# A change to a kernel

A Trainium2 kernel in raw Bass. Each change is traced through the code before it is run; then its result is given, and at the end why.

## The inputs

From the reference program:

~~~python
D_MODEL = 1024
BATCH = 1
SEQ = 128
DEPTH = 2
DEC_BATCH = 1
DEC_SEQ = 256
PAST_LEN = 128
GRID_W = 64
N_MIX = (DEPTH + 1) // 2
N_CONV = DEPTH // 2
MLA_HEADS = 8
MLA_NOPE = 64
MLA_ROPE = 32
MLA_V = 64
Q_LORA = 384
KV_LORA = 256
ROPE_BASE = 10000.0
Q_BLOCK = 128
RET_HEADS = 8
RET_DK = 64
RET_DV = 64
RET_CHUNK = 128
EVEN_SPLITS = (Q_LORA, KV_LORA, MLA_ROPE, RET_HEADS * RET_DK, RET_HEADS * RET_DK,
               RET_HEADS * RET_DV, RET_HEADS * RET_DV)
IN_EVEN = sum(EVEN_SPLITS)
MIX_WIDTH = MLA_HEADS * MLA_V + RET_HEADS * RET_DV
CONV_W = 3
D_FF = 2816
N_EXPERTS = 8
TOP_K = 2
D_FF_EXPERT = 2816
ALPHA = (2.0 * DEPTH) ** 0.25
BETA = (8.0 * DEPTH) ** -0.25
kernel_name = 'hybrid_mla_retention_shortconv_diffusion_step'
~~~

The reference program's inputs, by name, type and shape:

~~~text
x_prompt: float32 [1, 128, 1024]
x_sample: float32 [1, 256, 1024]
c: float32 [1, 1024]
cache_ckv: float32 [1, 1, 128, 256]
cache_kpe: float32 [1, 1, 128, 32]
state_ret_fwd: float32 [1, 1, 8, 64, 64]
state_ret_bwd: float32 [1, 1, 8, 64, 64]
c_ctx: float32 [1024]
w_mod: float32 [2, 1024, 6144]
b_mod: float32 [2, 6144]
ln_g: float32 [2, 2, 1024]
ln_b: float32 [2, 2, 1024]
w_in_mix: float32 [1, 1024, 2720]
q_a_gain: float32 [1, 384]
kv_a_gain: float32 [1, 256]
w_q_b: float32 [1, 384, 768]
w_kv_b: float32 [1, 256, 1024]
ret_decay_fwd: float32 [1, 8]
ret_decay_bwd: float32 [1, 8]
w_out_mix: float32 [1, 1024, 1024]
w_in_conv: float32 [1, 1024, 3072]
conv_w: float32 [1, 3, 1024]
w_out_conv: float32 [1, 1024, 1024]
ffn_gate: float32 [1, 1024, 2816]
ffn_up: float32 [1, 1024, 2816]
ffn_down: float32 [1, 2816, 1024]
router_w: float32 [1, 1024, 8]
router_b: float32 [1, 8]
exp_gate: float32 [1, 8, 1024, 2816]
exp_up: float32 [1, 8, 1024, 2816]
exp_down: float32 [1, 8, 2816, 1024]
~~~

## The kernel

This version passes the check below. Parts that the changes do not touch are left out, as marked.

~~~python
from contextlib import ExitStack
import numpy as np
import concourse.bass as bass
from concourse import mybir
from concourse.bass import ds
F32 = mybir.dt.float32
F32R = mybir.dt.float32r
I32 = mybir.dt.int32
ALU = mybir.AluOpType
ACT = mybir.ActivationFunctionType
AX = mybir.AxisListType.X
P = 128
D = 1024
KD = D // P
TILES = 3
T_ALL = TILES * P
PAST = 128
Q_LORA, KV_LORA, ROPE, NOPE, HEADS, DV = 384, 256, 32, 64, 8, 64
HD = HEADS * DV
KQ, KKV = Q_LORA // P, KV_LORA // P
IN_EVEN = Q_LORA + KV_LORA + ROPE + 4 * HD
FF = 2816
N_EXP = 8
# ... lines 24 to 28 left out
C_Q, C_KV, C_PE = 0, Q_LORA, Q_LORA + KV_LORA
C_RQ = C_PE + ROPE
C_RK, C_RV, C_RG = C_RQ + HD, C_RQ + 2 * HD, C_RQ + 3 * HD
PROJ_CHUNKS = [(0, C_RQ // 2), (C_RQ // 2, C_RQ // 2), (C_RQ, 512), (C_RK, 512), (C_RV, 512), (C_RG, 512)]
RET_CHUNKS = range(2, 6)
UNIT = 2048
RAW = 3
SPLIT = 3
AHEAD = 2
PAIR = 256
PAIRS = FF // PAIR
PHASE_PAIRS = [range(0, 6), range(6, PAIRS)]
PHASE_DOWN = [[2] * len(p) for p in PHASE_PAIRS]
WIDE = 2 * PAIR
CHUNK_PAIRS = [(0, 1), (2, 3), (4, 5), (6, 7), (8, 9), (10,)]
# ... lines 44 to 50 stand in the diff
MOD_IN_PROJ = [6, 7]
MOD_AFTER_PROJ = [8, 9]
# ... lines 53 to 61 left out
GATES = (4, 5, 10, 11, 16, 17)
MOD_POSTS = [sum(2 if MOD_CHUNKS[g][1] % 3 == 2 else 1 for g in MOD_ORDER[:i]) for i in range(len(MOD_ORDER) + 1)]
GATE_PLACE = [MOD_ORDER.index(g) for g in (4, 10, 16, 22)]
def _stream():
    out, at = [], {}
    def add(name, n, key=None):
        at[name if key is None else (name, key)] = len(out)
        out.extend((name, key, i) for i in range(n))
# ... lines 70 to 95 left out
    add("out1", 4)
    return out, at
# ... lines 98 to 104 stand in the diff
    return U_MOE + u
R_COND, R_QG, R_CONVW, R_BMOD = 0, 16, 19, 43
def _constants():
    i = np.arange(P, dtype=np.float32)
    row, col = i[:, None], i[None, :]
    parts = {}
# ... lines 111 to 140 left out
    at, cols = 0, {}
    for k, v in parts.items():
        cols[k] = (at, at + v.shape[1])
# ... lines 144 to 148 left out
def weight_unit(w, n, expert=None):
    def halves(mat, c0, width, k0, nk):
        half = (nk + 1) // 2
        src = mat.rearrange("(k p) n -> p k n", p=P)
        return [(b - a, src[:, k0 + a:k0 + b, c0:c0 + width]) for a, b in ((0, half), (half, nk))]
    def rows(mat, k0):
        src = mat.rearrange("(k p) n -> p k n", p=P)
        return [(1, src[:, k0 + a:k0 + a + 1, :]) for a in (0, 1)]
    def ffn(gate, up, down, i):
        for phase in (0, 1):
            pairs, downs = PHASE_PAIRS[phase], PHASE_DOWN[phase]
            if i < 2 * len(pairs):
                chunk = CHUNK_PAIRS[PHASE_CHUNKS[phase][i // 4]]
                c, k0 = chunk[0] * PAIR, 4 * (i % 2)
                if len(chunk) == 2:
                    return halves((gate, up)[i % 4 // 2], c, WIDE, k0, 4)
                return [(4, m.rearrange("(k p) n -> p k n", p=P)[:, k0:k0 + 4, c:c + PAIR]) for m in (gate, up)]
            i -= 2 * len(pairs)
            if i < len(downs):
# ... lines 168 to 174 stand in the diff
        return halves(w["w_mod"][layer], (2 * v + half) * 512, 512, 4 * i, 4)
    if name == "proj":
        c0, width = PROJ_CHUNKS[key[0]]
# ... lines 178 to 184 left out
    if name == "ffn":
        return ffn(w["ffn_gate"][0], w["ffn_up"][0], w["ffn_down"][0], key)
    if name == "conv":
# ... lines 188 to 194 stand in the diff
    return slice(0, first), slice(first, words)
def build(nc, t, outs):
    ctx = ExitStack()
    with ctx:
        sems = {}
        def sem(name):
            if name not in sems:
                sems[name] = ctx.enter_context(nc.semaphore(name))
            return sems[name]
        KB = 1024
        base = nc.sbuf_base
        base += (-base) % 64
        arena_bytes = nc.sbuf_usable_end - base - 256
        ctx.enter_context(nc.sbuf_tensor("arena", [P, (arena_bytes - 64) // 4], F32))
        at = [base + 64]
# ... lines 210 to 214 left out
        def place(name, shape, dtype, where, offset=0):
            return nc.alloc_sbuf_tensor_at(name, shape, dtype, offset=where + offset)
# ... lines 217 to 224 left out
        R_H, R_G, R_P, R_Y = region(24 * KB), region(24 * KB), region(36 * KB), region(12 * KB)
        R_S = region(9 * KB)
# ... lines 227 to 230 left out
        R_COND_T = region(4 * KB)
# ... lines 232 to 245 left out
        ident = cst("ident")
# ... lines 247 to 249 left out
        qnT = [place(f"qnT_{x}", [P, KQ, T_ALL], F32R, R_P, ret_cols + o * tile_bytes) for x, o in (("hi", 1), ("lo", 2))]
# ... lines 251 to 280 left out
        gT = [place(f"gT_{x}", [P, KD, T_ALL], F32R, R_G, o * KB) for x, o in (("hi", 0), ("lo", 12))]
# ... lines 282 to 285 left out
        m4_mid = [place(f"m4_mid_{x}", [P, 512], F32R, R_P, o * tile_bytes) for x, o in (("hi", 2), ("lo", 1))]
# ... lines 287 to 295 left out
        Y = place("Y", [P, TILES, D], F32, R_Y)
# ... lines 297 to 300 left out
        g_rows = place("g_rows", [P, D], F32, R_S, 4608)
# ... lines 302 to 305 left out
        y_dram = nc.dram_tensor("y_rows", [N_EXP * T_ALL, D], F32).ap()
        E = place("E", [P, 2, 3 * P], F32, R_Y, 6 * KB)
        ET = place("ET", [P, 2, 3 * P], F32, R_Y, 9 * KB)
        ckv_c = place("ckv_c", [P, KV_LORA], F32, R_S, 0)
# ... lines 310 to 317 stand in the diff
        ln_rows_late = place("ln_rows_late", [P, 2, D], F32, R_P, 27 * KB)
        posm = own("posm", [P, TILES, N_EXP + 1])
        wt = own("wt", [P, 2, TILES])
        y_at = own("y_at", [P, 2, TILES], I32)
        row_at = own("row_at", [P, 1], I32)
# ... lines 323 to 329 left out
        ps = ctx.enter_context(nc.psum_tensor("ps", [P, 8, 512], F32))
        block = ctx.enter_context(nc.Block())
        def val(k, per, e):
            return k if e is None else e * per + k
# ... lines 334 to 347 stand in the diff
            done = [0]
            def upto(n, ahead=AHEAD):
                while done[0] < min(n + ahead + 1, U_MOE + AHEAD + 1):
# ... lines 351 to 353 left out
        class Routed:
# ... lines 355 to 358 left out
                self.behind = [eng.alloc_register(f"{name}_{what}") for what in ("tiles", "parts")]
# ... lines 360 to 371 left out
            def by_tiles(self, e, expert):
# ... lines 373 to 382 left out
                with nc.body(f"{name}_more{e}", valid_engines=[self.kind]):
# ... lines 384 to 386 left out
                    with eng.Else():
                        expert(3, e, tiles0, parts0)
                        self.add(3)
                    eng.nop()
# ... lines 391 to 404 stand in the diff
        def product3(out, a, b, start, stop):
# ... lines 406 to 415 stand in the diff
            return m4_last[MOD_LAST.index(g)][:, :] if g in MOD_LAST else m4[:, :]
# ... lines 417 to 419 left out
        @block.sync
        def _(sp):
# ... lines 422 to 429 stand in the diff
                sp.dma_start(vec_rows[at:at + n, part, :], src).then_inc(sem(name), 16)
            rows(0, 8, 0, t["c_ctx"].rearrange("(r n) -> r n", n=P), "cond_in")
            rows(8, 8, 0, t["c"].rearrange("b (r n) -> (b r) n", n=P), "cond_in")
            sp.dma_start(const[:, :], t["const"]).then_inc(sem("const_in"), 16)
# ... lines 434 to 439 left out
            rows(80, 32, 1, t["ln_b"].rearrange("l s (r n) -> (l s r) n", n=P))
# ... lines 441 to 447 stand in the diff
                dst = outs[0][0] if i == 0 else outs[1][0, (i - 1) * P:i * P, :]
                sp.dma_start(dst, X[:, i, :]).then_inc(sem("y_stored"), 16)
            sp.wait_ge(sem("y_stored"), 16 * TILES)
# ... lines 451 to 456 left out
        def _(pool):
# ... lines 458 to 462 left out
            def get(dst, src, name):
                pool.dma_start(dst, src).then_inc(sem(name), 16)
            pool.wait_ge(sem("w_used"), 3)
            get(X[:, 0, :], t["x_prompt"][0], "x_in")
            get(X[:, 1:3, :], t["x_sample"][0].rearrange("(t p) d -> p t d", p=P), "x_in")
            pool.wait_ge(sem("w_used"), 2 * len(MOD_FIRST))
# ... lines 469 to 507 left out
            for k in range(4):
# ... lines 509 to 511 left out
                elif k == 3:
                    pool.wait_ge(sem("h_landed"), 16)
                    for e in range(1, N_EXP):
# ... lines 515 to 521 stand in the diff
                        pool.wait_ge(sem("by_lo"), KD)
                for j, name in enumerate(("ln_g", "ln_b")):
                    get((ln_rows, ln_rows, ln_rows_late, last_rows)[k][:, j, :], t[name][layer, sub].unsqueeze(0).broadcast_to([P, D]), "ln_rows_in")
# ... lines 525 to 538 left out
                        pool.wait_ge(sem("ln_rows_in"), 32 * (k + 1))
# ... lines 540 to 551 left out
        def _(pe):
            mm = nc.tensor.matmul
            pending = []
            def mod_products(g, halves=(0, 1)):
# ... lines 556 to 560 left out
                for half in halves:
                    w = Weights(pe, AT["mod", g] + half)
                    for k in range(4):
                        kc, cols = 4 * half + k, slice(k * 512, (k + 1) * 512)
# ... lines 565 to 895 left out
            def down(src, widths, unit, acc, tiles, first, last_phase, ready, e=None, by_tile=False, between=lambda: None):
# ... lines 897 to 918 left out
                for i in range(tiles):
                    at = k
# ... lines 921 to 947 left out
            for _ in down(mixT, [2] * 4, lambda j: U_OUT0 + j, all_banks, TILES, True, True, ready_mix, by_tile=True,
                          between=lambda: turn_x(1, (0,))):
                pass
            turn_x(1, (1,))
            def ffn(src, unit, tiles, e, before_unit=lambda u: None, before_tile=lambda u, i: None,
# ... lines 953 to 959 stand in the diff
                    pe.wait_ge(sem("prod_ready"), val(chunks0 + min(c // 2, CHUNKS - 1) + 1, per_chunk, e))
                    cols = c % 2 * PAIR
                    prev = c - 1 if tiles == 3 else c - 2
                    if e is None and c == PHASE_PAIRS[1][0]:
                        pe.wait_ge(sem("post_done"), MOD_POSTS[MOD_ORDER.index(MOD_IN_FFN[30])])
                    if pairs0 + prev >= 0 and prev >= 0:
                        pe.wait_ge(sem("pT_lo"), val(pairs0 + prev + 1, per, e))
                    for i in range(tiles):
                        b = (7 if i == 2 else 6) if tiles == 3 else 6 + c % 2
                        o = (i % 2) * PAIR
                        for j in (0, 1):
                            last = nc.tensor.transpose(ps[:, b, o + j * P:o + (j + 1) * P], prod[i][:, cols + j * P:cols + (j + 1) * P], ident)
                    last.then_inc(sem("pT_turned"), 1)
# ... lines 973 to 979 left out
                            pe.wait_ge(sem("sg_ready"), val(chunks0 + c, per_chunk, e))
# ... lines 981 to 1013 left out
                        pe.wait_ge(sem("prod_ready"), val(chunks0 + c + 1, per_chunk, e))
                    def ready(k):
                        if k % 2 == 0:
                            pe.wait_ge(sem("pT_lo"), val(pairs0 + pairs[0] + k // 2 + 1, per, e))
# ... lines 1018 to 1033 left out
                    pe.wait_ge(sem("pT_lo"), len(PHASE_PAIRS[0]) if u < 20 else PAIRS)
# ... lines 1035 to 1103 left out
            def gather(g, bank):
                pe.wait_ge(sem("sel_ready"), g + 1)
                for half in (0, 1):
                    cols = slice(half * 512, half * 512 + 512)
# ... lines 1108 to 1111 left out
                    last.then_inc(sem("g_out"), 1)
            def next_rows(g, bank):
                pe.wait_ge(sem("sel_ready"), g + 1)
                for i in range(TILES):
                    last = mm(ps[:, bank, 0:1], sel[:, i, :].bitcast(F32), cst("token")[:, i:i + 1],
                              start=i == 0, stop=i == TILES - 1)
                last.then_inc(sem("g_out"), 2)
            def turn_rows(g, bank, rows):
                for half in (0, 1):
                    pe.wait_ge(sem("g_in"), g * 2 + 2)
                    for k in range(4):
                        kc = 4 * half + k
                        last = nc.tensor.transpose(ps[:, bank + half, k * P:(k + 1) * P],
                                                   rows[:, kc * P:(kc + 1) * P], ident)
                    last.then_inc(sem("g_turned"), 1)
            gather(0, 4)
            mod_post(MOD_LAST[1], (0,))
            turn_rows(0, 4, g_rows)
            mod_post(MOD_LAST[1], (1,))
            pe.wait_ge(sem("counts_ready"), 1)
# ... lines 1132 to 1138 stand in the diff
                    if e:
                        pe.wait_ge(sem("y_staged"), tiles0)
                    for s in range(1, tiles):
                        g = tiles0 + s
                        gather(g, bank)
# ... lines 1144 to 1171 stand in the diff
        def _(act):
            split = splitter(lambda n: act_split(act, n))
# ... lines 1174 to 1178 left out
            def mod_copy(g):
                act.wait_ge(sem("w_used"), AT["mod", g] + 2)
                dst = gate_parts(g)[0] if g in GATES else mod_sums(g)
                nc.scalar.copy(dst, ps[:, 6, :]).then_inc(sem("m4_ready"), 1)
# ... lines 1183 to 1187 left out
            def modulate(norm, shift, scale, dst=None):
                for n in range(2 * TILES):
                    i, half = n // 2, n % 2
                    done = 2 * TILES * norm + n
                    cols = slice(i * P, (i + 1) * P)
# ... lines 1193 to 1225 left out
                act.wait_ge(sem("w_used"), n + 1)
# ... lines 1227 to 1263 left out
                    act.wait_ge(sem("w_used"), done + 1)
# ... lines 1265 to 1287 left out
                    act.wait_ge(sem("w_used"), AT["proj", (RET_CHUNKS[chunk], half)] + 1)
# ... lines 1289 to 1344 left out
            for i in range(TILES):
                act.wait_ge(sem("ret_out"), i + 1)
                nc.scalar.copy(mix[1][:, i, :], ps[:, 3 + i, :]).then_inc(sem("ret_in"), 1)
            def mix_hi(chunks):
                for k in chunks:
                    act.wait_ge(sem("mix_turned"), k + 1)
                    nc.scalar.copy(mixT[0][:, k, :], ps[:, 6 + k % 2, 0:T_ALL]).then_inc(sem("mixT_hi"), 1)
# ... lines 1352 to 1358 left out
            act.wait_ge(sem("folded"), 1)
            modulate(1, 2, 3)
# ... lines 1361 to 1367 stand in the diff
                    for i in range(tiles):
                        b = (7 if i == 2 else 6) if tiles == 3 else 6 + c % 2
                        o = (i % 2) * PAIR
                        last = nc.scalar.copy(prodT[0][:, k:k + 2, i * P:(i + 1) * P],
                                              ps[:, b, o:o + PAIR].rearrange("p (j n) -> p j n", j=2))
                    last.then_inc(sem("pT_hi"), 1)
                u = 0
                for phase in (0, 1):
                    waiting = []
                    for c in PHASE_CHUNKS[phase]:
                        wide = len(CHUNK_PAIRS[c]) == 2
                        for q in range(4 if wide else 2):
                            splits(u)
                            u += 1
                            if waiting:
                                hidden_hi(waiting.pop(0))
                            if q == 1:
                                act.wait_ge(sem("w_used"), val(unit(u - 1) + 1, FFN_UNITS, e))
                                n = WIDE if wide else PAIR
                                for i in range(tiles):
                                    last = nc.scalar.activation(prod[i][:, 0:n], ps[:, i, 0:n], ACT.Silu)
                                last.then_inc(sem("sg_ready"), 1)
                        waiting = list(CHUNK_PAIRS[c])
                    for d_ in range(len(PHASE_DOWN[phase])):
                        splits(u)
                        u += 1
                        if waiting:
                            hidden_hi(waiting.pop(0))
                    after_phase(phase, u)
            def dense_phase(phase, u):
                if phase == 0:
                    act.wait_ge(sem("w_used"), dense_unit(u - 1) + 1)
# ... lines 1400 to 1422 left out
                            act.wait_ge(sem("w_used"), unit + 1)
# ... lines 1424 to 1450 left out
            def rows_in(g, bank, rows):
                for half in (0, 1):
                    act.wait_ge(sem("g_out"), g * 2 + (half + 1))
                    nc.scalar.copy(rows[:, 512 * half:512 * half + 512], ps[:, bank + half, :]).then_inc(sem("g_in"), 1)
            def gathered_hi(g, bank, s):
                for half in (0, 1):
                    act.wait_ge(sem("g_turned"), g * 2 + (half + 1))
                    nc.scalar.copy(gT[0][:, 4 * half:4 * half + 4, s * P:(s + 1) * P],
                                   ps[:, bank + half, :].rearrange("p (k n) -> p k n", k=4)).then_inc(sem("g_hi"), 1)
            rows_in(0, 4, g_rows)
            gathered_hi(0, 4, 0)
            act.wait_ge(sem("h_landed"), 16)
            act.wait_ge(sem("y_filled"), 16 * N_EXP)
# ... lines 1464 to 1502 stand in the diff
        def _(dve):
            split = splitter(lambda n: dve_split(dve, n))
# ... lines 1505 to 1512 left out
            def gate_lo(g):
                if g not in low_part_done:
                    hi, lo = gate_parts(g)
                    dve.wait_ge(sem("m4_ready"), MOD_ORDER.index(g) + 1)
                    tt(lo, ps[:, 6, :], hi.bitcast(F32), ALU.subtract).then_inc(sem("m4_lo"), 1)
                    low_part_done.add(g)
            def mod_out(g, conds=(0, 1)):
                layer, v, half = MOD_CHUNKS[g]
                posts = MOD_POSTS[MOD_ORDER.index(g)]
                if v % 3 == 2:
# ... lines 1523 to 1526 left out
                    for cond in conds:
                        dve.wait_ge(sem("post_ready"), posts + cond + 1)
                        cols = slice(half * 512, half * 512 + 512)
                        bias = gate_bias_mid if g in MOD_MID else gate_bias_last if g in MOD_LAST else gate_bias
                        bank = 7 - cond if g in GATES else 7
                        tt(gate_bc[:, cond, cols], ps[:, bank, :], bias[:, cols], ALU.add).then_inc(sem("post_done"), 1)
                else:
# ... lines 1534 to 1536 left out
                    src = ps[:, 7, 0:8].rearrange("p (k c) -> p k c", c=2)
# ... lines 1538 to 1560 left out
                dve.wait_ge(sem("ln_rows_in"), 32 * (k + 1))
                tt(X[:, i, :], X[:, i, :], rows[:, 0, :], ALU.mult).then_inc(sem("x_scaled"), 1)
                dve.wait_ge(sem("x_scaled"), TILES * k + i + 1)
                tt(X[:, i, :], X[:, i, :], rows[:, 1, :], ALU.add).then_inc(sem("x_full"), 1)
# ... lines 1565 to 1578 left out
                        dve.wait_ge(sem("x_full"), TILES * (k - 1) + i + 1)
# ... lines 1580 to 1589 left out
                        dve.wait_ge(sem("ln_rows_in"), 32 * (k + 1))
# ... lines 1591 to 1619 left out
                        dve.wait_ge(sem("w_used"), last_unit + 1)
# ... lines 1621 to 1821 left out
            def mix_lo(chunks):
                for k in chunks:
                    dve.wait_ge(sem("mixT_hi"), k + 1)
                    tt(mixT[1][:, k, :], ps[:, 6 + k % 2, 0:T_ALL], mixT[0][:, k, :].bitcast(F32), ALU.subtract).then_inc(sem("mixT_ready"), 1)
# ... lines 1826 to 1833 left out
            acc = lambda i: ps[:, 2 * i:2 * i + 2, :]
            layer_norm(0, acc, sums_ready(0, U_OUT0 + 3))
# ... lines 1836 to 1842 stand in the diff
                    for i in range(tiles):
                        b = (7 if i == 2 else 6) if tiles == 3 else 6 + c % 2
                        o = (i % 2) * PAIR
                        last = tt(prodT[1][:, k:k + 2, i * P:(i + 1) * P],
                                  ps[:, b, o:o + PAIR].rearrange("p (j n) -> p j n", j=2),
                                  prodT[0][:, k:k + 2, i * P:(i + 1) * P].bitcast(F32), ALU.subtract)
                    last.then_inc(sem("pT_lo"), 1)
                u = 0
                for phase in (0, 1):
                    waiting = []
                    for c in PHASE_CHUNKS[phase]:
                        wide = len(CHUNK_PAIRS[c]) == 2
                        for _ in range(4 if wide else 2):
                            splits(u)
                            u += 1
                            if waiting:
                                hidden_lo(waiting.pop(0))
                        waiting = list(CHUNK_PAIRS[c])
                        dve.wait_ge(sem("sg_ready"), val(chunks0 + c + 1, per_chunk, e))
                        dve.wait_ge(sem("w_used"), val(unit(u - 1) + 1, FFN_UNITS, e))
                        for i in range(tiles):
                            up = ps[:, tiles + i, :] if wide else ps[:, i, PAIR:2 * PAIR]
                            n = WIDE if wide else PAIR
                            last = tt(prod[i][:, 0:n], prod[i][:, 0:n], up, ALU.mult)
                        last.then_inc(sem("prod_ready"), 1)
# ... lines 1868 to 1875 left out
                    dve.wait_ge(sem("w_used"), dense_unit(u - 1) + 1)
# ... lines 1877 to 1880 left out
                    dve.wait_ge(sem("x_full"), TILES)
# ... lines 1882 to 1921 left out
                                dve.wait_ge(sem("w_used"), unit + 1)
# ... lines 1923 to 1937 left out
                                dve.wait_ge(sem("w_used"), unit + 1)
# ... lines 1939 to 1990 left out
            def select(g, s, column):
                for i in range(TILES):
                    last = ts(sel[:, i, :], cst("iota"), float(s * P), posm[:, i, column], ALU.add, ALU.is_equal)
                last.then_inc(sem("sel_ready"), 1)
            def gathered_lo(g, bank, s):
                for half in (0, 1):
                    cols = slice(s * P, (s + 1) * P)
                    dve.wait_ge(sem("g_hi"), g * 2 + (half + 1))
                    tt(gT[1][:, 4 * half:4 * half + 4, cols], ps[:, bank + half, :].rearrange("p (k n) -> p k n", k=4),
                       gT[0][:, 4 * half:4 * half + 4, cols].bitcast(F32), ALU.subtract).then_inc(sem("g_lo"), 1)
# ... lines 2001 to 2013 left out
            dve.nop().then_inc(sem("y_at_ready"), 1)
            mod_out(MOD_LAST[1])
            gathered_lo(0, 4, 0)
# ... lines 2017 to 2061 stand in the diff
                chain(ts(y, y, wt[:, 0, i:i + 1], None, ALU.mult))
                chain(stt(y, y_two[:, i, :], wt[:, 1, i:i + 1], y, ALU.mult, ALU.add))
            layer_norm(3, lambda i: Y[:, i, :].rearrange("p (a n) -> p a n", a=2), combined)
# ... lines 2065 to 2085 left out
~~~

## The check

Each version is built for the chip and then run in the instruction-level simulator with its race detector on. The run must end, and the outputs must be finite and agree with the reference within bounds. A version can fail by a data race, a semaphore race, a deadlock, NaN or inf, wrong values, a read of memory that it has not written, or a refusal by the build. The simulator fills memory that was never written with NaN and refuses most reads of bytes that still belong to an earlier tile.

## Change 1, to the kernel above

~~~diff
--- before.py
+++ after.py
@@ -44,7 +44,30 @@
 PHASE_CHUNKS = [range(0, 3), range(3, 6)]
 CHUNKS = len(CHUNK_PAIRS)
 FFN_UNITS = 3 * PAIRS
-GATHER_AT = FFN_UNITS - 5
+EXP_CHUNKS = [(0, 1024), (1024, 896), (1920, 896)]
+EXP_GROUPS = [(2, 2, 2, 2), (1, 2, 2, 2), (2, 2, 2, 1)]
+EXP_ORDER = [(kind, c, i) for kind, c, part in
+             (("gate", 0, range(4)), ("up", 0, range(4)), ("gate", 1, range(4)), ("down", 0, range(4)), ("up", 1, range(4)),
+              ("gate", 2, range(4)), ("down", 1, range(2)), ("up", 2, range(4)), ("down", 1, range(2, 4)),
+              ("down", 2, range(4))) for i in part]
+EXP_UNITS = len(EXP_ORDER)
+EXP_BLOCKS = FF // P
+GROUPS = 4 * len(EXP_CHUNKS)
+def exp_at(kind, c, i=3):
+    return EXP_ORDER.index((kind, c, i))
+TURN_AT = {exp_at("gate", c + 1, i): [4 * c + i] for c in (0, 1) for i in range(4)}
+TURN_AT |= {exp_at("down", 1, 2): [8, 9], exp_at("down", 1, 3): [10, 11]}
+ROWS_AT, TURN_ROWS_AT = exp_at("up", 2, 0), EXP_UNITS - 3
+def group_blocks(g):
+    sizes = EXP_GROUPS[g // 4]
+    return sum(sizes[:g % 4]), sizes[g % 4]
+def turns_at(u, tiles):
+    groups = TURN_AT.get(u, [])
+    if tiles > 1 and u == exp_at("down", 1, 2):
+        return []
+    return TURN_AT[u - 1] + groups if tiles > 1 and u == exp_at("down", 1, 3) else groups
+def flat_banks(ps, base, first, n):
+    return ps.rearrange("p b n -> p (b n)")[:, 512 * base + first:512 * base + first + n]
 COUNT_AT = 8
 MOD_CHUNKS = [(layer, v, h) for layer in (0, 1) for v in range(6) for h in (0, 1)]
 MOD_FIRST = [0, 1, 2, 3]
@@ -98,7 +121,7 @@
 STREAM, AT = _stream()
 U_MOE = len(STREAM)
 U_KV, U_QA, U_QB, U_OUT0, U_OUT1 = (AT[x] for x in ("kv", "qa", "qb", "out0", "out1"))
-assert FFN_UNITS % RAW == 0 and FFN_UNITS % SPLIT == 0
+assert EXP_UNITS % RAW == 0 and EXP_UNITS % SPLIT == 0
 def dense_unit(u):
     return AT["ffn", u]
 def expert_unit(u):
@@ -168,7 +191,16 @@
                 return rows(down, 2 * pairs[0] + 2 * i)
             i -= len(downs)
     if n >= U_MOE:
-        return ffn(w["exp_gate"][0][expert], w["exp_up"][0][expert], w["exp_down"][0][expert], n - U_MOE)
+        kind, c, i = EXP_ORDER[(n - U_MOE) % EXP_UNITS]
+        c0, width = EXP_CHUNKS[c]
+        src = w[f"exp_{kind}"][0][expert].rearrange("(k p) n -> p k n", p=P)
+        if kind != "down":
+            return [(1, src[:, 2 * i + j:2 * i + j + 1, c0:c0 + width]) for j in (0, 1)]
+        first, blocks = group_blocks(4 * c + i)
+        first += c0 // P
+        if blocks == 2:
+            return [(1, src[:, first + j:first + j + 1, :]) for j in (0, 1)]
+        return [(1, src[:, first:first + 1, 512 * j:512 * j + 512]) for j in (0, 1)]
     name, key, i = STREAM[n]
     if name == "mod":
         layer, v, half = MOD_CHUNKS[key]
@@ -188,7 +220,11 @@
         return halves(w["w_in_conv"][0], (1, 2, 0)[key[1]] * D + key[0] * 256, 256, 0, KD)
     return rows(w["w_out_mix" if name == "out0" else "w_out_conv"][0], 2 * i)
 def unit_parts(n):
-    name, key, _ = STREAM[n] if n < U_MOE else ("moe", None, 0)
+    if n >= U_MOE:
+        kind, c, i = EXP_ORDER[(n - U_MOE) % EXP_UNITS]
+        half = EXP_CHUNKS[c][1] if kind != "down" else D // 2 * group_blocks(4 * c + i)[1]
+        return slice(0, half), slice(half, 2 * half)
+    name, key, _ = STREAM[n]
     first, words = {"qa": (2 * HD, KQ * HD), "qb": (2 * HEADS * ROPE, KQ * HEADS * ROPE)}.get(name, (UNIT // 2, UNIT))
     if name == "proj":
         first, words = (c * PROJ_CHUNKS[key[0]][1] for c in (2, 4))
@@ -310,8 +346,10 @@
         kv_gain = place("kv_gain", [P, KV_LORA], F32, R_S, 1 * KB)
         junk = place("junk", [P, Q_LORA], F32, R_G, 3 * KB)
         prod_dense = place("prod_dense", [P, 3, WIDE], F32, R_G, 18 * KB)
-        prod_exp = place("prod_exp", [P, 2, WIDE], F32, R_S)
-        prod_exp_more = place("prod_exp_more", [P, 1, WIDE], F32, R_COND_T, 1536)
+        prod_one = place("prod_one", [P, 1, D], F32, R_S)
+        prod_more = place("prod_more", [P, TILES, D], F32, R_P, 24 * KB)
+        oneT = [place(f"oneT_{x}", [P, EXP_BLOCKS, P], F32R, R_P, o * KB) for x, o in (("hi", 0), ("lo", 11))]
+        moreT = [place(f"moreT_{x}", [P, 8, T_ALL], F32R, R_P, o * KB) for x, o in (("hi", 0), ("lo", 12))]
         sel = place("sel", [P, TILES, P], F32R, R_COND_T)
         ret_s = place("ret_s", [P, 2, 4, P], F32, R_S)
         rank_tab = place("rank_tab", [P, 2, P], F32, R_P, 26 * KB)
@@ -334,14 +372,14 @@
         def act_split(act, n, e=None):
             s = n % SPLIT
             if n >= SPLIT:
-                act.wait_ge(sem("w_used"), val(n - SPLIT + 1, FFN_UNITS, e))
+                act.wait_ge(sem("w_used"), val(n - SPLIT + 1, EXP_UNITS, e))
             for part, cols in enumerate(unit_parts(n)):
-                act.wait_ge(sem(f"raw_landed{n % RAW}_{part}"), val(16 * (n // RAW + 1), 16 * FFN_UNITS // RAW, e))
+                act.wait_ge(sem(f"raw_landed{n % RAW}_{part}"), val(16 * (n // RAW + 1), 16 * EXP_UNITS // RAW, e))
                 nc.scalar.copy(w_hi[:, s, cols], raw[:, n % RAW, cols]).then_inc(sem("w_hi_ready"), 1)
         def dve_split(dve, n, e=None):
             s = n % SPLIT
             for part, cols in enumerate(unit_parts(n)):
-                dve.wait_ge(sem("w_hi_ready"), val(2 * n + part + 1, 2 * FFN_UNITS, e))
+                dve.wait_ge(sem("w_hi_ready"), val(2 * n + part + 1, 2 * EXP_UNITS, e))
                 nc.vector.tensor_tensor(w_lo[:, s, cols], raw[:, n % RAW, cols], w_hi[:, s, cols].bitcast(F32),
                                         ALU.subtract).then_inc(sem("w_ready"), 1)
         def splitter(one):
@@ -391,14 +429,14 @@
                     eng.br(f"{name}_next{e}")
                 nc.switch_bb(f"{name}_next{e}")
         def split_in_loop(eng, one, u, e):
-            if u + AHEAD < FFN_UNITS:
+            if u + AHEAD < EXP_UNITS:
                 if u:
                     one(eng, U_MOE + u + AHEAD, e)
             elif e < N_EXP - 1:
                 one(eng, U_MOE + u + AHEAD, e)
         class Weights:
             def __init__(self, pe, n, e=None):
-                pe.wait_ge(sem("w_ready"), val(2 * n + 2, 2 * FFN_UNITS, e))
+                pe.wait_ge(sem("w_ready"), val(2 * n + 2, 2 * EXP_UNITS, e))
                 self.hi, self.lo = w_hi[:, n % SPLIT, :], w_lo[:, n % SPLIT, :]
             def used(self, ins):
                 ins.then_inc(sem("w_used"), 1)
@@ -406,10 +444,12 @@
             nc.tensor.matmul(out, a[0], b[0], start=start, stop=False)
             nc.tensor.matmul(out, a[0], b[1], start=False, stop=False)
             return nc.tensor.matmul(out, a[1], b[0], start=False, stop=stop)
-        def hidden(e):
-            if e is None:
-                return [prod_dense[:, i, :] for i in range(TILES)]
-            return [prod_exp[:, 0, :], prod_exp[:, 1, :], prod_exp_more[:, 0, :]]
+        def hidden(tiles):
+            return (prod_one, oneT) if tiles == 1 else (prod_more, moreT)
+        def hidden_block(tiles, c, block):
+            return block + (EXP_CHUNKS[c][0] // P if tiles == 1 else 0)
+        def turn_place(tiles, g, i):
+            return (7 if i == 2 else 6) if tiles == 3 else 6 + g % 2, (i % 2) * PAIR
         def mod_sums(g):
             if g in MOD_MID:
                 return proj[:, 2, 0:HD]
@@ -422,8 +462,9 @@
             def load(n, e=None):
                 for (nk, src), (part, cols) in zip(weight_unit(t, n, e), enumerate(unit_parts(n))):
                     if n >= RAW:
-                        parts = part + 1 if cols.stop <= unit_parts(n - RAW)[part].stop else 2
-                        sp.wait_ge(sem("w_ready"), val(2 * (n - RAW) + parts, 2 * FFN_UNITS, e))
+                        prev = unit_parts(n - RAW + (EXP_UNITS if e and n - RAW < U_MOE else 0))
+                        parts = part + 1 if cols.stop <= prev[part].stop else 2
+                        sp.wait_ge(sem("w_ready"), val(2 * (n - RAW) + parts, 2 * EXP_UNITS, e))
                     dst = raw[:, n % RAW, cols].rearrange("p (k n) -> p k n", k=nk)
                     sp.dma_start(dst, src).then_inc(sem(f"raw_landed{n % RAW}_{part}"), 16)
             def rows(at, n, part, src, name="rows_in"):
@@ -441,7 +482,7 @@
             for n in range(1, U_MOE):
                 load(n)
             for e in range(N_EXP):
-                for u in range(FFN_UNITS):
+                for u in range(EXP_UNITS):
                     load(U_MOE + u, e)
             for i in range(TILES):
                 sp.wait_ge(sem(f"y_ready{i}"), 1)
@@ -515,7 +556,7 @@
                         pool.wait_ge(sem("row_ready"), e)
                         pool.indirect_dma_start(g_rows[:, :], None, h_dram, bass.IndirectOffsetOnAxis(row_at[:, 0:1], 0)
                                                 ).then_inc(sem("rows_landed"), 16)
-                    pool.wait_ge(sem("w_used"), U_MOE + (N_EXP - 1) * FFN_UNITS + 1)
+                    pool.wait_ge(sem("w_used"), U_MOE + (N_EXP - 1) * EXP_UNITS + 1)
                 else:
                     pool.wait_ge(sem("x_full"), TILES * k)
                     if k == 2:
@@ -953,7 +994,7 @@
                     after_unit=lambda u: None, after_phase=lambda phase: None, between=lambda: None):
                 pairs0, chunks0 = (0, 0) if e is None else (PAIRS, CHUNKS)
                 per, per_chunk = (None, None) if e is None else (PAIRS, CHUNKS)
-                prod = hidden(e)
+                prod = [prod_dense[:, i, :] for i in range(TILES)]
                 single = tiles == 1
                 acc = (lambda i, half: 2 + half) if single else all_banks
                 def turn_prod(c):
@@ -1132,7 +1173,7 @@
             route = Routed(pe, mybir.EngineType.PE, "pe")
             pe.wait_ge(sem("post_done"), MOD_POSTS[-1])
             def expert(tiles, e, tiles0, parts0):
-                bank = 6 if tiles == 3 else 4
+                bank, rows_bank = (6 if tiles == 3 else 4), (0, 4, 6)[tiles - 1]
                 pe.wait_ge(sem("g_hi"), tiles0 * 2 + 2)
                 pe.wait_ge(sem("g_lo"), tiles0 * 2 + 2)
                 if tiles > 1:
@@ -1144,28 +1185,88 @@
                         turn_rows(g, bank, g_rows_more)
                         pe.wait_ge(sem("g_hi"), g * 2 + 2)
                         pe.wait_ge(sem("g_lo"), g * 2 + 2)
-                def between(u):
+                prod, prodT_ = hidden(tiles)
+                turned, weighed, gated = PAIRS + e * GROUPS, CHUNKS + 2 * len(EXP_CHUNKS) * e, CHUNKS + len(EXP_CHUNKS) * e
+                def bank_of(kind, i):
+                    return {"gate": 0, "up": 2, "down": 4}[kind] if tiles == 1 else 2 * i
+                def turn_prod(g):
+                    c, (first, n) = g // 4, group_blocks(g)
+                    prev = g - 1 if tiles == 3 else g - 2
+                    pe.wait_ge(sem("prod_ready"), weighed + 2 * c + (1 if first + n <= 4 else 2))
+                    if prev >= 0:
+                        pe.wait_ge(sem("pT_lo"), turned + prev + 1)
+                    for i in range(tiles):
+                        b, o = turn_place(tiles, g, i)
+                        for j in range(n):
+                            last = nc.tensor.transpose(ps[:, b, o + j * P:o + (j + 1) * P],
+                                                       prod[:, i, (first + j) * P:(first + j + 1) * P], ident)
+                    last.then_inc(sem("pT_turned"), 1)
+                def banks_free(u, kind, c, i):
+                    if tiles == 1:
+                        if u == 2 and e:
+                            pe.wait_ge(sem("y_staged"), tiles0)
+                        if c and i == 0 and kind == "gate":
+                            pe.wait_ge(sem("sg_ready"), gated + c)
+                        if c and i == 0 and kind == "up":
+                            pe.wait_ge(sem("prod_ready"), weighed + 2 * c)
+                    elif i == 0 or u == exp_at("down", 1, 2):
+                        if kind == "gate" and c:
+                            pe.wait_ge(sem("prod_ready"), weighed + 2 * c)
+                        elif kind == "up":
+                            pe.wait_ge(sem("sg_ready"), gated + c + 1)
+                            if c == 1:
+                                pe.wait_ge(sem("y_part"), parts0 + tiles)
+                            elif c == 2:
+                                pe.wait_ge(sem("y_mid"), parts0 + tiles)
+                        elif kind == "down" and c < 2:
+                            if i == 0:
+                                pe.wait_ge(sem("sg_ready"), gated + c + 2)
+                            else:
+                                pe.wait_ge(sem("prod_ready"), weighed + 6)
+                for u, (kind, c, i) in enumerate(EXP_ORDER):
+                    banks_free(u, kind, c, i)
+                    w = Weights(pe, expert_unit(u), e)
+                    if kind == "down":
+                        first, n = group_blocks(4 * c + i)
+                        pe.wait_ge(sem("pT_lo"), turned + 4 * c + i + 1)
+                        begins = (u, 0) == (exp_at("down", 0, 0), 0) if tiles == 1 else u in (
+                            exp_at("down", 0, 0), exp_at("down", 1, 0), exp_at("down", 1, 2))
+                        ends = u == EXP_UNITS - 1 if tiles == 1 else u in (exp_at("down", 0), exp_at("down", 1, 1), EXP_UNITS - 1)
+                        for j in range(n):
+                            k = hidden_block(tiles, c, first + j)
+                            for s in range(tiles):
+                                for half in (0, 1):
+                                    cols = slice(j * D + half * 512, j * D + half * 512 + 512)
+                                    last = product3(ps[:, bank_of(kind, s) + half, :],
+                                                    [x[:, k, s * P:(s + 1) * P] for x in prodT_],
+                                                    (w.hi[:, cols], w.lo[:, cols]), begins and j == 0, ends and j == n - 1)
+                    else:
+                        width = EXP_CHUNKS[c][1]
+                        for s in range(tiles):
+                            for j in (0, 1):
+                                for half, n in ((0, 512), (1, width - 512)):
+                                    cols = slice(j * width + half * 512, j * width + half * 512 + n)
+                                    last = product3(ps[:, bank_of(kind, s) + half, 0:n],
+                                                    [x[:, 2 * i + j, s * P:(s + 1) * P] for x in gT],
+                                                    (w.hi[:, cols], w.lo[:, cols]), i + j == 0, i == 3 and j == 1)
+                    w.used(last)
+                    for g in turns_at(u, tiles):
+                        turn_prod(g)
                     if u == COUNT_AT:
                         route.load(e + 1)
-                    if e and tiles == 1 and u == 2:
-                        pe.wait_ge(sem("y_staged"), tiles0)
-                    elif e == N_EXP - 1:
-                        pass
-                    elif u == (GATHER_AT if tiles == 3 else GATHER_AT - 2):
-                        if tiles == 3:
-                            pe.wait_ge(sem("pT_lo"), val(PAIRS + PAIRS, PAIRS, e))
-                        next_rows(tiles0 + tiles, bank)
-                    elif u == GATHER_AT + 2:
+                    if e == N_EXP - 1:
+                        continue
+                    if u == (TURN_ROWS_AT - 1 if tiles == 3 else ROWS_AT):
+                        if tiles == 1:
+                            pe.wait_ge(sem("sg_ready"), gated + 3)
+                        elif tiles == 3:
+                            pe.wait_ge(sem("pT_lo"), turned + GROUPS)
+                        next_rows(tiles0 + tiles, rows_bank)
+                    elif u == TURN_ROWS_AT:
                         pe.wait_ge(sem("rows_landed"), 16 * (e + 1))
-                        turn_rows(tiles0 + tiles, bank, g_rows)
-                def sums_out(phase):
-                    if tiles == 1:
-                        return
-                    if phase == 0:
-                        pe.wait_ge(sem("y_part"), parts0 + tiles)
-                    else:
-                        pe.wait_ge(sem("y_staged"), tiles0 + (tiles - 1))
-                ffn(gT, expert_unit, tiles, e, after_unit=between, after_phase=sums_out)
+                        turn_rows(tiles0 + tiles, rows_bank, g_rows)
+                if tiles > 1:
+                    pe.wait_ge(sem("y_staged"), tiles0 + (tiles - 1))
             for e in range(N_EXP):
                 route.by_tiles(e, expert)
         @block.scalar
@@ -1361,7 +1462,7 @@
             def ffn(unit, tiles, e, splits, after_phase):
                 pairs0, chunks0 = (0, 0) if e is None else (PAIRS, CHUNKS)
                 per, per_chunk = (None, None) if e is None else (PAIRS, CHUNKS)
-                prod = hidden(e)
+                prod = [prod_dense[:, i, :] for i in range(TILES)]
                 def hidden_hi(c):
                     act.wait_ge(sem("pT_turned"), val(pairs0 + c + 1, per, e))
                     k = 2 * (c - PHASE_PAIRS[0 if c < 6 else 1][0])
@@ -1464,39 +1565,56 @@
             act.wait_ge(sem("counts_ready"), 1)
             route = Routed(act, mybir.EngineType.Activation, "act")
             def expert(tiles, e, tiles0, parts0):
-                bank = 6 if tiles == 3 else 4
+                bank, rows_bank = (6 if tiles == 3 else 4), (0, 4, 6)[tiles - 1]
                 if tiles > 1:
                     for s in range(1, tiles):
                         g = tiles0 + s
                         rows_in(g, bank, g_rows_more)
                         gathered_hi(g, bank, s)
-                def splits(u):
+                prod, prodT_ = hidden(tiles)
+                def hidden_hi(g):
+                    act.wait_ge(sem("pT_turned"), PAIRS + e * GROUPS + g + 1)
+                    first, n = group_blocks(g)
+                    k = hidden_block(tiles, g // 4, first)
+                    for i in range(tiles):
+                        b, o = turn_place(tiles, g, i)
+                        last = nc.scalar.copy(prodT_[0][:, k:k + n, i * P:(i + 1) * P],
+                                              ps[:, b, o:o + n * P].rearrange("p (j n) -> p j n", j=n))
+                    last.then_inc(sem("pT_hi"), 1)
+                def sums_at(u):
+                    act.wait_ge(sem("w_used"), val(expert_unit(u) + 1, EXP_UNITS, e))
+                for u, (kind, c, i) in enumerate(EXP_ORDER):
                     if u == COUNT_AT:
                         route.load(e + 1)
                     split_in_loop(act, act_split, u, e)
-                    if u == GATHER_AT + 3 and e < N_EXP - 1:
-                        gathered_hi(tiles0 + tiles, bank, 0)
-                def stage(phase, u):
-                    if tiles == 1 and phase == 0:
-                        return
-                    if e and (tiles == 1 or phase == 0):
+                    if u == TURN_ROWS_AT + 1 and e < N_EXP - 1:
+                        gathered_hi(tiles0 + tiles, rows_bank, 0)
+                    for g in turns_at(u, tiles):
+                        hidden_hi(g)
+                    if kind == "gate" and i == 3:
+                        sums_at(u)
+                        for s in range(tiles):
+                            n = EXP_CHUNKS[c][1]
+                            last = nc.scalar.activation(prod[:, s, 0:n], flat_banks(ps, 2 * s, 0, n), ACT.Silu)
+                        last.then_inc(sem("sg_ready"), 1)
+                    if tiles > 1 and u == exp_at("down", 0):
+                        if e:
+                            act.wait_ge(sem("y_landed"), tiles0 * 16)
+                        sums_at(u)
+                        for s in range(tiles):
+                            nc.scalar.copy(Y[:, s, :], flat_banks(ps, 2 * s, 0, D)).then_inc(sem("y_part"), 1)
+                if tiles == 1:
+                    if e:
                         act.wait_ge(sem("y_landed"), tiles0 * 16)
-                    if tiles == 1 or phase == 0:
-                        act.wait_ge(sem("w_used"), val(expert_unit(u), FFN_UNITS, e))
-                    for s in range(tiles):
-                        out = Y[:, s, :].rearrange("p (a n) -> p a n", a=2)
-                        if phase == 0:
-                            nc.scalar.copy(out, ps[:, 2 * s:2 * s + 2, :]).then_inc(sem("y_part"), 1)
-                            continue
-                        if tiles == 1:
-                            nc.scalar.copy(out, ps[:, 2:4, :]).then_inc(sem("y_staged"), 1)
-                        act.wait_ge(sem("y_staged"), tiles0 + (s + 1))
-                        at = e * T_ALL + s * P
-                        act.dma_start(y_dram[at:at + P, :], Y[:, s, :]).then_inc(sem("y_landed"), 16)
-                ffn(expert_unit, tiles, e, splits, stage)
+                    sums_at(EXP_UNITS - 1)
+                    nc.scalar.copy(Y[:, 0, :], flat_banks(ps, 4, 0, D)).then_inc(sem("y_staged"), 1)
+                for s in range(tiles):
+                    act.wait_ge(sem("y_staged"), tiles0 + (s + 1))
+                    at = e * T_ALL + s * P
+                    act.dma_start(y_dram[at:at + P, :], Y[:, s, :]).then_inc(sem("y_landed"), 16)
             for e in range(N_EXP):
                 route.by_tiles(e, expert)
-                split_in_loop(act, act_split, FFN_UNITS, e)
+                split_in_loop(act, act_split, EXP_UNITS, e)
             act.wait_ge(sem("y_landed"), route.so_far()[0] * 16)
             act.nop().then_inc(sem("y_all"), 1)
         @block.vector
@@ -1836,7 +1954,7 @@
             def ffn(unit, tiles, e, splits, after_phase):
                 pairs0, chunks0 = (0, 0) if e is None else (PAIRS, CHUNKS)
                 per, per_chunk = (None, None) if e is None else (PAIRS, CHUNKS)
-                prod = hidden(e)
+                prod = [prod_dense[:, i, :] for i in range(TILES)]
                 def hidden_lo(c):
                     dve.wait_ge(sem("pT_hi"), val(pairs0 + c + 1, per, e))
                     k = 2 * (c - PHASE_PAIRS[0 if c < 6 else 1][0])
@@ -2017,45 +2135,67 @@
             dve.wait_ge(sem("counts_ready"), 1)
             route = Routed(dve, mybir.EngineType.DVE, "dve")
             def expert(tiles, e, tiles0, parts0):
-                bank = 6 if tiles == 3 else 4
+                bank, rows_bank = (6 if tiles == 3 else 4), (0, 4, 6)[tiles - 1]
                 if tiles > 1:
                     for s in range(1, tiles):
                         g = tiles0 + s
                         dve.wait_ge(sem("g_out"), g * 2)
                         select(g, s, slice(e, e + 1))
                         gathered_lo(g, bank, s)
-                def splits(u):
+                prod, prodT_ = hidden(tiles)
+                rows_at = TURN_ROWS_AT - 1 if tiles == 3 else ROWS_AT
+                g_next = tiles0 + tiles
+                def hidden_lo(g):
+                    dve.wait_ge(sem("pT_hi"), PAIRS + e * GROUPS + g + 1)
+                    first, n = group_blocks(g)
+                    k = hidden_block(tiles, g // 4, first)
+                    for i in range(tiles):
+                        b, o = turn_place(tiles, g, i)
+                        part = (slice(None), slice(k, k + n), slice(i * P, (i + 1) * P))
+                        last = tt(prodT_[1][part], ps[:, b, o:o + n * P].rearrange("p (j n) -> p j n", j=n),
+                                  prodT_[0][part].bitcast(F32), ALU.subtract)
+                    last.then_inc(sem("pT_lo"), 1)
+                def sums_at(u):
+                    dve.wait_ge(sem("w_used"), val(expert_unit(u) + 1, EXP_UNITS, e))
+                def next_tile(u):
+                    if u == rows_at - 1:
+                        dve.wait_ge(sem("g_out"), g_next * 2)
+                        select(g_next, 0, slice(e + 1, e + 2))
+                    elif u == rows_at + 1:
+                        if e:
+                            dve.wait_ge(sem("rows_landed"), 16 * e)
+                        dve.wait_ge(sem("g_out"), g_next * 2 + 2)
+                        nc.vector.tensor_copy(row_at[:, :], ps[:, rows_bank, 0:1]).then_inc(sem("row_ready"), 1)
+                        dve.nop().then_inc(sem("g_in"), 2)
+                    if u == TURN_ROWS_AT + 1:
+                        gathered_lo(g_next, rows_bank, 0)
+                for u, (kind, c, i) in enumerate(EXP_ORDER):
                     if e == 0 and 1 <= u < TILES:
                         full_rows(2, u)
                     split_in_loop(dve, dve_split, u, e)
                     if u == COUNT_AT:
                         route.load(e + 1)
-                    g, at = tiles0 + tiles, (GATHER_AT if tiles == 3 else GATHER_AT - 2)
-                    if e == N_EXP - 1:
-                        pass
-                    elif u == at - 1:
-                        dve.wait_ge(sem("g_out"), g * 2)
-                        select(g, 0, slice(e + 1, e + 2))
-                    elif u == at + 1:
-                        if e:
-                            dve.wait_ge(sem("rows_landed"), 16 * e)
-                        dve.wait_ge(sem("g_out"), g * 2 + 2)
-                        nc.vector.tensor_copy(row_at[:, :], ps[:, bank, 0:1]).then_inc(sem("row_ready"), 1)
-                        dve.nop().then_inc(sem("g_in"), 2)
-                    elif u == GATHER_AT + 3:
-                        gathered_lo(g, bank, 0)
-                def way_back(phase, u):
-                    if tiles == 1 or phase == 0:
-                        return
-                    dve.wait_ge(sem("w_used"), val(expert_unit(u), FFN_UNITS, e))
-                    for s in range(tiles):
-                        dve.wait_ge(sem("y_part"), parts0 + (s + 1))
-                        y = Y[:, s, :].rearrange("p (a n) -> p a n", a=2)
-                        tt(y, ps[:, 2 * s:2 * s + 2, :], y, ALU.add).then_inc(sem("y_staged"), 1)
-                ffn(expert_unit, tiles, e, splits, way_back)
+                    if e < N_EXP - 1:
+                        next_tile(u)
+                    for g in turns_at(u, tiles):
+                        hidden_lo(g)
+                    if kind == "up" and i == 3:
+                        dve.wait_ge(sem("sg_ready"), CHUNKS + len(EXP_CHUNKS) * e + c + 1)
+                        sums_at(u)
+                        for first, n in ((0, 512), (512, EXP_CHUNKS[c][1] - 512)):
+                            for s in range(tiles):
+                                up = flat_banks(ps, 2 if tiles == 1 else 2 * s, first, n)
+                                last = tt(prod[:, s, first:first + n], prod[:, s, first:first + n], up, ALU.mult)
+                            last.then_inc(sem("prod_ready"), 1)
+                    if tiles > 1 and u in (exp_at("down", 1, 1), EXP_UNITS - 1):
+                        before, after = ("y_part", "y_mid") if u < EXP_UNITS - 1 else ("y_mid", "y_staged")
+                        sums_at(u)
+                        for s in range(tiles):
+                            dve.wait_ge(sem(before), parts0 + (s + 1))
+                            tt(Y[:, s, :], flat_banks(ps, 2 * s, 0, D), Y[:, s, :], ALU.add).then_inc(sem(after), 1)
             for e in range(N_EXP):
                 route.by_tiles(e, expert)
-                split_in_loop(dve, dve_split, FFN_UNITS, e)
+                split_in_loop(dve, dve_split, EXP_UNITS, e)
             def combined(i):
                 y = Y[:, i, :]
                 dve.wait_ge(sem(f"y_in{i}"), 32)
~~~

### Trace

1. Hunks in order.
- Constants: `EXP_ORDER` has 36 units (33 before), `GROUPS` = 12, plus `TURN_AT`, `ROWS_AT`, `TURN_ROWS_AT`, `turns_at`, `flat_banks`.
- The assert moves to `EXP_UNITS`.
- `weight_unit` and `unit_parts` get new expert slices.
- `prod_one` (R_S), `prod_more`, `oneT`, `moreT` (R_P) replace `prod_exp*`.
- `act_split`, `dve_split`, `split_in_loop`, `Weights`: the stride becomes 36.
- `hidden` is rewritten; `hidden_block` and `turn_place` are new helpers.
- SP `load`: `prev` is recomputed; the loop runs 36 units.
- Pool: the `w_used` wait uses 36.
- PE, ACT and DVE dense `ffn` use `prod_dense` directly.
- PE, ACT and DVE `expert` are rewritten; `y_mid` is new; banks 0 to 7 are used.

2. Unit indices. gate0 0-3, up0 4-7, gate1 8-11, down0 12-15, up1 16-19, gate2 20-23, down1(0,1) 24-25, up2 26-29, down1(2,3) 30-31, down2 32-35. 36 divides by 3. `TURN_AT`: units 8-11 turn groups 0-3, units 20-23 turn 4-7, 30 turns [8,9], 31 turns [10,11]; with tiles > 1, unit 31 turns all of 8-11. `ROWS_AT` = 26, `TURN_ROWS_AT` = 33. Chunks hold 8+7+7 = 22 blocks and end at column 2816.

3. Weight slices. A gate unit holds rows 2i and 2i+1, `width` words each; PE reads `j * width + half * 512`, which agrees. A one-block down unit (group 4 or 11) has half = 512 and two 512-column pieces; PE reads j = 0, columns 0:1024, which agrees. Does `(n - U_MOE) % 36` serve the prefetched units 36, 37 and 38? They map to units 0, 1 and 2, with counts `e*36 + n`, equal to the next expert's. For `load` with e ≥ 1 and u < 3, `prev` is unit 33+u. After unit 35 (parts 0:512, 512:1024), unit 2's part 0 stops at 1024 > 512, so parts = 2 and both halves are awaited.

4. Semaphore counts. `prod_ready` gains 2 per chunk, 6 per expert, after 6 dense posts; `weighed` = 6 + 6e. `sg_ready` gains 3 per expert; `gated` = 6 + 3e. `pT_*` gain 12 after 11 dense posts. `turn_prod` waits for the first post when `first + n <= 4` (columns below 512). Group 5 has first 1, n 2 (first post); group 6 ends at block 5 (second post). `y_mid` gains `tiles` for each multi-tile expert, like `y_part`; the meaning of `parts0` lies in left-out lines.

5. tiles = 1, PSUM. Gate uses banks 0-1, up 2-3, down 4-5, turns 6-7.
- The previous gathered rows were turned in `rows_bank` 0-1; the opening `g_hi`/`g_lo` waits cover both readers before gate0 writes.
- Silu (ACT, banks 0-1) and the product (DVE, 2-3) are followed by the `sg_ready` and `prod_ready` waits in `banks_free`.
- Down writes 4-5 at unit 12, after `y_staged >= tiles0` at u == 2.
- `next_rows` writes bank 0 at unit 26 after `sg_ready >= gated + 3`. `turn_rows` waits `g_in`, posted by `dve.nop()` behind the `tensor_copy` of `ps[:, rows_bank, 0:1]`. The Trainium skill (PSUM — Partial Sum Buffer) says an increment on a trailing nop is no completion signal. The line `pe.wait_ge(sem("rows_landed"), 16 * (e + 1))` closes it: that DMA waits `row_ready`, attached to the copy.

6. tiles = 1, the `prod` buffer. Can Silu of chunk 1 overwrite `prod[:, 0, 0:896]` while PE still transposes chunk 0? At ACT's u = 11 the order is `hidden_hi(3)`, then `sums_at(11)`, then Silu. `hidden_hi(3)` waits `pT_turned` for group 3, attached to the last transpose, so all reads are done. At u = 23 `hidden_hi(7)` does the same. The next expert's Silu follows `hidden_hi(11)`. `oneT` takes 22 × 512 B = 11 KiB each, a separate block per group; its rewrite by the next expert follows later `pT_turned` posts on PE.

7. tiles = 1, deadlock test. ACT at u = 8 splits unit 10 (needs `w_used` of unit 7), then waits for group 0. PE turns group 0 after unit 8 and needs `prod_ready`, posted by DVE at its u = 7 after `sums_at(7)`. DVE's u = 7 first splits unit 9, needing only ACT's u = 7. At unit 30 PE turns 8 and 9, waiting `pT_lo` 6 and 7; at 31, group 10 waits `pT_lo` 8 from DVE's u = 30. Unit 32 waits for the same count. `select` at DVE u = 25 precedes `next_rows`; `row_ready` at u = 27 needs `g_out` from unit 26. No cycle appears.

8. Multi-tile `moreT` reuse. `hidden_block` adds no chunk offset, so chunks share blocks 0-7. Chunk 1 is written at units 20-23; `pT_turned` follows matmuls 12-15 on PE, and the Trainium skill (TensorE: Matmul & The Clock Gate) states matmuls complete in program order. Unit 30 reads blocks 3-4 and unit 31 blocks 5-6 of chunk 1; chunk 2 groups write blocks 0-6. `turns_at` defers all four until after unit 31's matmuls, which removes the overlap.

9. Multi-tile banks 2s, 2s+1.
- gate0 → up0 waits `sg_ready` gated+1; gate1 waits `prod_ready` weighed+2.
- down0 waits gated+2; up1 waits `y_part`; gate2 waits weighed+4.
- Unit 24 waits gated+3 and begins a fresh group; up2 waits `y_mid`, posted at DVE u = 25.
- Unit 30 waits weighed+6 and begins; units 31-35 accumulate; DVE adds at u = 35.
The three partial sums cover all 22 blocks. On leaving, PE waits `y_staged >= tiles0 + tiles - 1`, leaving the last tile's banks (2-3 or 4-5) unread. A following single-tile expert waits `y_staged >= tiles0` at u == 2, before touching bank 2; a multi-tile one waits at entry. With tiles = 2, banks 4-5 hold the rows, free of accumulators. With tiles = 3, `next_rows` at 32 waits `turned + GROUPS` before bank 6, and DVE's `select` at u = 31 precedes its `hidden_lo` waits.

10. Same-engine and Y checks. DVE's second add reads Y after waiting on `y_mid`. ACT's Y write waits `y_landed`. The two product posts touch disjoint columns. With tiles = 3, group g waits `pT_lo` g−1, which DVE supplies at the same u or an earlier one, once its split there is done; at the same u that is the split of u+2, which needs only unit u−1 used.

11. Placement. `prod_one` takes R_S 0-4096, below `g_rows` at 4608. `prod_more` takes R_P 24-36 KiB, exactly the region's end, and overlaps `ln_rows_late` (27-35 KiB) and `rank_tab`. DVE reads norm rows in `full_rows(2, u)` at e = 0, u = 1, 2; ACT's Silu at u = 3 follows `act_split` of unit 5, needing unit 2 used, which does not by itself follow DVE's u = 2. `sums_at(3)` needs unit 3, split at DVE u = 1 after `full_rows(2, 1)` was issued. `full_rows(2, 2)` is therefore not visibly ordered, but it matters only if expert 0 has more than one tile and those rows lie in `ln_rows_late`; `full_rows` is partly left out. The placements of `prodT`, `g_rows_more`, `last_rows` and `y_two` are also left out.

12. Weighing. Counts, slices and waits close for the printed paths. The one open suspicion is `prod_more` over `ln_rows_late`, needing a multi-tile expert 0; 384 tokens × 2 over 8 experts average 96 rows, so one tile is likelier. The riskiest access on the single-tile path is Silu over `prod_one`, closed by `hidden_hi`'s `pT_turned` wait. The version is expected to pass.

Verdict before the run: it passes the check (chance of passing: 66 in 100).

### Result

The version failed with a data race.

~~~text
RaceCondition: Single-core race (core 0)
WRITE(prod_more_147) without proper synchronization with prior op READ(ln_rows_late_155) which is DVE instruction #771, but this WRITE is only synchronized with DVE instructions through #770.
Prior Instruction I-40384 : DVE TensorTensor wait:S[ln_rows_in]>=96 out=[dt.float32@X_52_set+2048:[[3072, 128], [1, 1024]]] in=[dt.float32@X_52_set+2048:[[3072, 128], [1, 1024]], dt.float32@ln_rows_late_155_set:[[2048, 128], [1, 1024]]] op=AluOpType.mult  update:S[x_scaled]++1
Current Instruction I-32474 : ACT Activation wait:S[w_used]>=120 out=[dt.float32@prod_more_147_set:[[3072, 128], [1, 1024]]] in=[dt.float32@ps_set:[[4096, 128], [1, 1024]], 0, 1, 0] func=ActivationFunctionType.Silu 
~~~

## Trying a fix

Step 11 found this. The message's current line is Silu's write to `prod_more`, waiting only for `w_used` 120; its prior line is `full_rows(2, 2)` multiplying by `ln_rows_late`, DVE #771, one past the ordered #770. Silu needs `x_full` 9, which covers both norm-row reads.

~~~diff
--- before.py
+++ after.py
@@ -1593,4 +1593,6 @@
                         hidden_hi(g)
                     if kind == "gate" and i == 3:
+                        if tiles > 1 and e == 0 and c == 0:
+                            act.wait_ge(sem("x_full"), 3 * TILES)
                         sums_at(u)
                         for s in range(tiles):
~~~

The ninth `x_full` post comes from the last add of `full_rows(2, 2)`, behind its multiply, so both rows are read before any tile of `prod_more` is written. DVE posts it at u = 2, without needing ACT's first Silu, so no cycle arises. No later `x_full` post follows. The remaining risk is a second fault on the multi-tile path or in a left-out placement over R_P. Chance of passing: 84 in 100.

The patched version passed the check.

The run confirms that the order the patch adds was missing and that no further fault shows in the check; the patched version was not run on a chip. That the ninth post belongs to `full_rows(2, 2)` rests on the printed count `TILES * k + i + 1`, since some calls of `full_rows` stand in left-out lines. The patch cures the fault; it holds ACT back once, at expert 0's first multi-tile Silu. Issuing `full_rows(2, 2)` at DVE's u = 1, ahead of its split, would order the pair too, through `w_ready` and `w_used`; that was not run.

## Why change 1 failed

Engines are ordered only by semaphores, as the Trainium skill (Trainium Architecture — The Big Picture) states. Before the change the expert Silu wrote `prod_exp` (R_S) and `prod_exp_more` (R_COND_T), so it never touched `ln_rows_late` in R_P.

On a chip a multiply behind the reported write would read its Silu output in place of the first 256 gain columns, and one behind the next tile's Silu in place of the other gain columns too; DVE likely wins the timing (not run), but nothing guarantees it.

The trace in hindsight. Step 11 named the pair and left it open on two conditions. The second could be read from Pool's tuple `(ln_rows, ln_rows, ln_rows_late, last_rows)[k]`, which gives `ln_rows_late` for k = 2, and from the DVE lines, which multiply by `rows[:, 0, :]`. The line that binds `rows` is left out; the message's prior line confirms it.

Step 12 dismissed the first condition: "average 96 rows, so one tile is likelier". The mean is right, but it bounds no single expert; even routing was assumed without support. The reported write to `prod_more` shows that expert 0 had more than one tile in this run. Step 12's "Counts, slices and waits close for the printed paths" was false as well, since step 11 had found a pair with no closing wait. An unordered pair on a reachable branch, with no closing line, should have outranked the closed `prod_one` access and given a verdict of failure. Step 5's "The previous gathered rows were turned in `rows_bank` 0-1" holds only after a single-tile expert: `turn_rows(0, 4, g_rows)` uses banks 4-5 for expert 0, and a multi-tile expert turns the next rows in banks 4-5 or 6-7. The `g_hi` and `g_lo` waits that it names cover those banks too.

To carry over. When a change places a buffer over bytes that an older tensor still holds, find the older tensor's last accesses to those bytes and, on every data-dependent branch that can be reached, an order from them to the new buffer's first writes. Between two engines that order is a chain of semaphores. An average load does not rule a branch out.
